# RWKV time-mixing, sparse latent attention and gated feed-forward in one trunk

A Trainium2 kernel in Tile, and a series of changes to it. Each change is traced through the code, then its result is given.

The kernel carries 1024 tokens in two halves of 512 through an RWKV layer, feed-forward layers and a sparse attention layer, with the main projections done as three matmuls over high and low parts. In `rwkv_proj` a key loop, a value loop and a receptance loop each walk eight 128-feature blocks, and `k_rest` turns each key block into its parts of the spilled arrays `bkd`, `vad` and `nsd`. The generators `tinv_dve` read `nsd` back and invert 32 × 32 triangular blocks on the Vector engine, and `tinv_merge` joins them with small matmuls; the hooks `between` and `betweenv` advance this work inside the projection loops. Tiles of one tag share a fixed number of slots, and a tile keeps its slot until its last access. Dependencies between instructions follow from the order in which the code touches each tile, so a reader waits only for writes that stand before it in the code.

## The inputs

The reference program's inputs, by name, type and shape:

~~~text
x: float32 [1, 1024, 1024]
c: float32 [1, 1024]
ada_w: float32 [2, 1024, 6144]
ada_b: float32 [2, 6144]
ln_g: float32 [2, 2, 1024]
ln_b: float32 [2, 2, 1024]
ffn_w_in: float32 [2, 1024, 5632]
ffn_w_out: float32 [2, 2816, 1024]
rwkv_mu: float32 [1, 6, 1024]
rwkv_w_rkv: float32 [1, 3, 1024, 1024]
rwkv_w0: float32 [1, 1024]
rwkv_w1: float32 [1, 1024, 64]
rwkv_w2: float32 [1, 64, 1024]
rwkv_a0: float32 [1, 1024]
rwkv_a1: float32 [1, 1024, 64]
rwkv_a2: float32 [1, 64, 1024]
rwkv_v0: float32 [0, 1024]
rwkv_v1: float32 [0, 1024, 32]
rwkv_v2: float32 [0, 32, 1024]
rwkv_g1: float32 [1, 1024, 160]
rwkv_g2: float32 [1, 160, 1024]
rwkv_k_k: float32 [1, 1024]
rwkv_k_a: float32 [1, 1024]
rwkv_r_k: float32 [1, 16, 64]
rwkv_lnx_g: float32 [1, 1024]
rwkv_lnx_b: float32 [1, 1024]
rwkv_w_out: float32 [1, 1024, 1024]
dsa_w_in: float32 [1, 1024, 1736]
dsa_kv_norm: float32 [1, 128]
dsa_w_uk: float32 [1, 16, 64, 128]
dsa_w_uv: float32 [1, 16, 128, 64]
dsa_w_out: float32 [1, 1024, 1024]
rel_bias: float32 [32, 16]
~~~

## The kernel

This version passes the check below. Parts that the changes do not touch are left out, as marked.

~~~python
import math
from contextlib import ExitStack
import numpy as np
import concourse.bass as bass
import concourse.tile as tile
from concourse import mybir
from concourse._compat import with_exitstack
F32 = mybir.dt.float32
F32R = mybir.dt.float32r
BF16 = mybir.dt.bfloat16
I32 = mybir.dt.int32
I16 = mybir.dt.int16
AF = mybir.ActivationFunctionType
OP = mybir.AluOpType
AX = mybir.AxisListType
PSUM = bass.MemoryType.PSUM
P = 128
T = 1024
D = 1024
KT = D // P
HN = 512
NTT = HN // P
FH = 2816
FT = FH // P
LAG = 2
KAPPA = math.exp(-0.5)
ALPHA = 4.0 ** 0.25
LN_EPS = 1e-5
GN_EPS = 64e-5
RMS_EPS = 1e-6
NEG = -1.0e30
LOWEST = -3.0e38
TOPK = 256
C_ID, C_CEN, C_M, C_M64, C_RST, C_CS, C_CN, C_BLK, C_E4 = 0, 128, 256, 512, 576, 640, 768, 896, 1024
C_ALL = 1025
def constants():
    a = np.zeros((P, C_ALL), np.float32)
    p = np.arange(P)
    a[:, C_ID:C_ID + P] = np.eye(P)
    a[:, C_CEN:C_CEN + P] = np.eye(P) - (p[:, None] // 64 == p[None, :] // 64) / 64.0
    s, t = p % 64, np.arange(64)
    for e in range(2):
        krow = (p // 64) != e
        a[:, C_M + e * 64:C_M + e * 64 + 64] = (s[:, None] < t[None, :]) & krow[:, None]
        a[:, C_M + 128 + e * 64:C_M + 192 + e * 64] = s[:, None] <= t[None, :]
    a[:, C_M64:C_M64 + 64] = s[:, None] > t[None, :]
    a[:, C_RST:C_RST + 64] = (t != 0)[None, :]
    a[:, C_CS:C_CS + P] = np.where(p[None, :] <= p[:, None], 0.0, LOWEST)
    a[:, C_CN:C_CN + P] = np.where(p[None, :] <= p[:, None], 0.0, NEG)
    a[:, C_BLK:C_BLK + P] = p[:, None] // 64 == p[None, :] // 64
    a[0:P:32, C_E4] = 1.0
    oh = np.zeros((32, 384), np.float32)
    for i in range(384):
        n = 255 - i
        if 0 <= n <= 127:
            if n < 16:
                bk = n
            else:
                bk = min(31, 16 + int(np.float32(np.log(np.float32(n / 16.0))) / math.log(8.0) * 16))
            oh[bk, i] += 1.0
            oh[31, i] -= 1.0
    return a, oh
def dap(ap, off, dims):
    return bass.AP(tensor=ap.tensor, offset=ap.offset + off, ap=[list(d) for d in dims])
@with_exitstack
def trunk(ctx, tc, a, out):
    nc = tc.nc
    S = ctx.enter_context
    def pool(st, name, bufs=1, space=None, side=None):
        kw = {} if space is None else {"space": space}
        if side:
            kw["side"] = side
        return st.enter_context(tc.tile_pool(name=name, bufs=bufs, reuse_waits="tile", **kw))
    cp = pool(ctx, "const")
    wp = pool(ctx, "w")
    cur = []
    def banks(st, name, **bufs):
        cur.append((pool(st, name, space=PSUM), bufs))
        st.callback(cur.pop)
    def psx(tag):
        p, bufs = cur[-1]
        return p.tile([P, 512], F32, tag=tag, bufs=bufs[tag], name="ps" + tag)
    psg, pst, psu = (lambda: psx("g")), (lambda: psx("t")), (lambda: psx("u"))
    quad = lambda: [psg(), psg(), psg(), psx("x")]
    mm = nc.tensor.matmul
    V = nc.vector
    A = nc.scalar
    G = nc.gpsimd
    dma = nc.sync.dma_start
    def act(o, i, f=AF.Identity, **kw):
        return A.activation(o, i, f, **kw)
    lastv = [None]
    def sub(eng, lo, x, hi):
        i = eng.tensor_tensor(lo, x, hi.bitcast(F32), op=OP.subtract)
        if eng is V:
            lastv[0] = i
    def hilo(hi, lo, x, eng=G):
        V.tensor_scalar(hi, x, 1.0, None, op0=OP.mult)
        sub(eng, lo, x, hi)
    def gmul(o, x, y):
        G.tensor_tensor(o, x, y, op=OP.mult)
    cst = cp.tile([P, C_ALL], F32, name="cst")
    dma(cst, a["cst"])
    ident = cst[:, C_ID:C_ID + P]
    e4 = cst[:, C_E4:C_E4 + 1]
    NV1, NV2 = 104, 112
    vf = cp.tile([P, NV1 + NV2 + 48], F32, name="vf")
    modf = cp.tile([P, 2, 48], F32, name="modf")
    sa = ExitStack()
    banks(sa, "psA", t=2, u=1, g=2, l=3)
    with ExitStack() as st:
        p0 = pool(st, "p0")
        r1 = p0.tile([P, P], F32, name="r1")
        r2 = p0.tile([P, P], F32, name="r2")
        r3 = p0.tile([P, P], F32, name="r3")
        n = 0
        for nm in ("rwkv_mu", "rwkv_w0", "rwkv_a0", "rwkv_k_k", "rwkv_k_a", "rwkv_r_k", "rwkv_lnx_g", "rwkv_lnx_b"):
            k = 48 if nm == "rwkv_mu" else 8
            if nm in ("rwkv_lnx_g", "rwkv_lnx_b"):
                for b in range(2):
                    dma(r1[n:n + k, 64 * b:64 * b + 64], dap(a[nm], P * b, [[256, 4], [64, 2], [1, 64]]))
            else:
                dma(r1[n:n + k, :], dap(a[nm], 0, [[P, k], [1, P]]))
            n += k
        dma(r2[0:32, :], dap(a["ln_g"], 0, [[P, 32], [1, P]]))
        dma(r2[32:64, :], dap(a["ln_b"], 0, [[P, 32], [1, P]]))
        dma(r2[64:112, :], dap(a["ada_b"], 0, [[P, 48], [1, P]]))
        dma(r3[0:48, :], dap(a["ada_b"], 6 * D, [[P, 48], [1, P]]))
        c8 = p0.tile([8, P], F32, name="c8")
        dma(c8, dap(a["c"], 0, [[P, 8], [1, P]]))
        s8 = p0.tile([8, P], F32, name="s8")
# ... lines 132 to 138 left out
        csr = cp.tile([P, 8, 32], F32, name="csr")
# ... lines 140 to 145 left out
    ommu = cp.tile([P, 48], F32, name="ommu")
    V.tensor_scalar(ommu, mu, -1.0, 1.0, op0=OP.mult, op1=OP.add)
    omka = cp.tile([P, 8], F32, name="omka")
    V.tensor_scalar(omka, kav, -1.0, 1.0, op0=OP.mult, op1=OP.add)
    ones = cp.tile([P, 1], F32, name="ones")
    V.memset(ones, 1.0)
    mhalf = cp.tile([P, 8], F32, name="mhalf")
    V.memset(mhalf, -0.5)
    gne = cp.tile([P, 1], F32, name="gne")
    V.memset(gne, GN_EPS)
    blk = cst[:, C_BLK:C_BLK + P]
    low = [V, V, G]
    def wst():
        return wp.tile([P, 1024], F32, tag="wst", bufs=3, name="wst")
    def split(st, n=1024, step=512):
        hi, lo = [], []
        for c in range(0, n, step):
            m = min(step, n - c)
            h_ = wp.tile([P, 512], F32R, tag="whi", bufs=6, name="whi")
            l_ = wp.tile([P, 512], F32R, tag="wlo", bufs=6, name="wlo")
            A.copy(h_[:, :m], st[:, c:c + m])
            sub(low[0], l_[:, :m], st[:, c:c + m], h_[:, :m])
            low.append(low.pop(0))
            hi.append(h_)
            lo.append(l_)
        return hi, lo
    def wcols(w, off, ld, ncol=P):
        st = wst()
        dma(st[:, :KT * ncol].rearrange("p (k n) -> p k n", n=ncol), dap(w, off, [[ld, P], [P * ld, KT], [1, ncol]]))
        kp = 512 // ncol
        hi, lo = split(st, KT * ncol, kp * ncol)
        v = lambda t: [t[k // kp][:, k % kp * ncol:k % kp * ncol + ncol] for k in range(KT)]
        return v(hi), v(lo)
    def wrows(w, k0, nk, col, ld, perm=False):
        st = wst()
        st3 = st[:, :nk * 512].rearrange("p (k n) -> p k n", n=512)
        if perm:
            for b in range(2):
                dma(st3[64 * b:64 * b + 64], dap(w, (k0 + b) * P * ld + col, [[ld, 64], [64 * ld, 2], [1, 512]]))
        else:
            dma(st3, dap(w, k0 * P * ld + col, [[ld, P], [P * ld, nk], [1, 512]]))
        hi, lo = split(st, nk * 512)
        return hi, lo
    def mm3(o, lh, ll, rh, rl, first, last):
        mm(o, lh, rh, start=first, stop=False)
        mm(o, lh, rl, start=False, stop=False)
        mm(o, ll, rh, start=False, stop=last)
    bank = ["g"]
    def proj_fm(w, off, ld, xhi, xlo, ncol=P, c=slice(0, 512)):
        wh, wl = wcols(w, off, ld, ncol)
        o = psx(bank[0])
        for k in range(KT):
            mm3(o[:ncol, c], wh[k], wl[k], xhi[k][:, c], xlo[k][:, c], k == 0, k == KT - 1)
        return o
    modd = [tc.dram_tile([48, P], F32, name=f"modd{l}") for l in range(2)]
    def ada(l, j0, j1, stage, tmp):
        for j in range(j0, j1):
            o = psx("l")
            for k2 in range(4):
                st = stage()
                dma(st.rearrange("p (k n) -> p k n", n=512),
                    dap(a["ada_w"], l * D * 6 * D + 2 * k2 * P * 6 * D + j * 512, [[6 * D, P], [P * 6 * D, 2], [1, 512]]))
                for i in range(2):
                    k = 2 * k2 + i
                    q = 32 * (k % 4)
                    mm(o[q:q + 32, :], csr[:, k, :], st[:, i * 512:i * 512 + 512], start=k < 4, stop=k >= 4,
                       skip_group_check=True)
                if k2 < 3:
                    yield
            pm = tmp()
            A.copy(pm, o)
            mp = pst()
            for i in range(4):
                mm(mp[:, i:i + 1], pm[:, i * P:(i + 1) * P], e4, start=i == 0, stop=True, skip_group_check=True)
            V.tensor_tensor(modf[:, l, j * 4:j * 4 + 4], mp[:, 0:4], adb[l][:, j * 4:j * 4 + 4], op=OP.add)
            yield
    def take(gen, n=1000):
        for _ in range(n):
            if next(gen, gen) is gen:
                return
    es = [slice(0, 64), slice(64, 128)]
    def weave(ga, na, gb, nb):
        ia = ib = 0
        while ga or gb:
            if ga and (not gb or ia * nb <= ib * na):
                ia += 1
                ga = None if next(ga, ga) is ga else ga
            else:
                ib += 1
                gb = None if next(gb, gb) is gb else gb
# ... lines 236 to 251 left out
    def ada_done(l, tmp):
        pt = pst()
        nc.tensor.transpose(pt[:48, :P], modf[:, l, :], ident)
        r = tmp()[:48, :P]
        V.tensor_copy(r, pt[:48, :P])
        dma(modd[l], r)
    hsc = cp.tile([P, 4, 8], F32, name="hsc")
    hbi = cp.tile([P, 4, 8], F32, name="hbi")
    def hin_vec(l, s):
        i = 2 * l + s
        sh = modf[:, l, 24 * s:24 * s + 8]
        sc = modf[:, l, 24 * s + 8:24 * s + 16]
        if i == 0:
            V.tensor_scalar(hsc[:, 0, :], sc, 1.0, None, op0=OP.add)
            V.tensor_copy(hbi[:, 0, :], sh)
        else:
            pl, p_s = (i - 1) // 2, (i - 1) % 2
            V.scalar_tensor_tensor(hsc[:, i, :], sc, 1.0, lng(pl, p_s), op0=OP.add, op1=OP.mult)
            V.scalar_tensor_tensor(hbi[:, i, :], sc, 1.0, lnb(pl, p_s), op0=OP.add, op1=OP.mult)
            V.tensor_tensor(hbi[:, i, :], hbi[:, i, :], sh, op=OP.add)
    BW = 384
    bsd = tc.dram_tile([16, P * (BW + 1)], F32, name="bsd")
    def bias_table():
        st = wst()
        rb_, oh_, gr = st[0:32, 0:16], st[0:32, 128:512], st[0:16, 512:896]
        dma(rb_, a["rel_bias"])
        dma(oh_, a["onehot"])
        o = pst()
        mm(o[:16, 0:BW], rb_, oh_, start=True, stop=True)
        V.tensor_copy(gr, o[:16, 0:BW])
        dma(bsd.rearrange("h (q i) -> h q i", i=BW + 1)[:, :, 0:BW], gr[:, None, :].to_broadcast([16, P, BW]))
    with ExitStack() as st:
        ta = pool(st, "ada0")
        take(ada(0, 0, 4, lambda: ta.tile([P, D], F32, tag="ast", bufs=12, name="ast"),
                 lambda: ta.tile([P, 512], F32, tag="pm", bufs=2, name="pm")))
# ... lines 287 to 299 left out
    f1 = cp.tile([P, KT, 16], F32, name="f1")
    f2 = cp.tile([P, KT, 16], F32, name="f2")
    hcar = cp.tile([P, KT], F32, name="hcar")
    def ptile(p1, tag="tmp", bufs=7):
        return p1.tile([P, HN], F32, tag=tag, bufs=bufs, name=tag)
    def mixer(hf, p1, h):
        def mix(m, ft):
            t = ptile(p1)
            act(t, h[ft][:, 1:513], scale=ommu[:, m * 8 + ft:m * 8 + ft + 1])
            V.scalar_tensor_tensor(t, h[ft][:, 0:512], mu[:, m * 8 + ft:m * 8 + ft + 1], t, op0=OP.mult, op1=OP.add)
            return t
        return mix
    def rwkv_head(hf, p1, res):
        h = [p1.tile([P, 513], F32, tag="h", bufs=8, name="h") for _ in range(KT)]
# ... lines 314 to 338 left out
        lr = lambda: p1.tile([P, 1024], F32, tag="lr", bufs=2, name="lr")
# ... lines 340 to 344 left out
        gb_ = p1.tile([P, KT, 32], F32, tag="lr2", name="lr2")
# ... lines 346 to 367 left out
        yield
    def rwkv_proj(hf, p1, head, between, betweenv):
        tmp = lambda tag="tmp", bufs=7: ptile(p1, tag, bufs)
        h, tw, w2 = head
        mix = mixer(hf, p1, h)
        def mix2(m):
            hi, lo = [], []
            for ft in range(KT):
                t = mix(m, ft)
                hi.append(p1.tile([P, HN], F32R, tag="xs", bufs=20, name="xs"))
                lo.append(p1.tile([P, HN], F32R, tag="xs", bufs=20, name="xs"))
                hilo(hi[ft], lo[ft], t, V if ft % 3 == 2 else G)
            return hi, lo
        dd, av = [], []
        rstb = cst[:, None, C_RST:C_RST + 64].to_broadcast([P, 8, 64])
        rst = tmp("rst", 1)
        V.tensor_copy(rst.rearrange("p (c t) -> p c t", t=64), rstb)
        def low_rank_out():
            for ft in range(KT):
                o = psg()
                mm(o, w2[0:64, ft * P:(ft + 1) * P], tw[0:64, :], start=True, stop=True)
                sg = tmp()
                act(sg, o, AF.Sigmoid, bias=w0[:, ft:ft + 1])
                o = psg()
                mm(o, w2[64:128, ft * P:(ft + 1) * P], tw[64:128, :], start=True, stop=True)
                av.append(p1.tile([P, HN], F32, tag="ak", bufs=16, name="av"))
                act(av[ft], o, AF.Sigmoid, bias=a0[:, ft:ft + 1])
                cs = tmp()
                V.tensor_tensor_scan(cs, rst, sg, 0.0, op0=OP.mult, op1=OP.add)
                c3 = cs.rearrange("p (c t) -> p c t", t=64)
                d = p1.tile([P, 8, 65], F32, tag="d", bufs=8, name="d")
                V.tensor_tensor(d[:, :, 1:65], c3, c3[:, :, 31:32].to_broadcast([P, 8, 64]), op=OP.subtract)
                V.tensor_scalar(d[:, :, 0], c3[:, :, 31], -1.0, None, op0=OP.mult)
                dd.append(d)
        def spill(arr, t):
            if arr in "bk":
                for e in range(2):
                    dma(bkd[hf][64 * e:64 * e + 64, spill.ft, "bk".index(arr) ^ e, :], t[64 * e:64 * e + 64, :])
            else:
                dma(vad[hf][:, "var".index(arr), spill.ft, :], t)
        v3 = lambda t: t.rearrange("p (c t) -> p c t", t=64)
        xh, xl = mix2(1)
        low_rank_out()
        kt, rn = [], []
        def k_rest(ft):
            spill.ft = ft
            kkn = rn[ft]
            act(kkn, kkn, AF.Ln)
            act(kkn, kkn, AF.Exp, scale=-0.5)
            em = p1.tile([P, 8, 65], F32, tag="em", bufs=2, name="em")
            act(em, dd[ft], AF.Exp, scale=KAPPA)
            act(dd[ft], dd[ft], AF.Exp, scale=-KAPPA)
            V.tensor_copy(f1[:, ft, hf * 8:hf * 8 + 8], dd[ft][:, :, 64])
            V.tensor_copy(f2[:, ft, hf * 8:hf * 8 + 8], em[:, :, 0])
            V.scalar_tensor_tensor(kkn, kt[ft], kkv[:, ft:ft + 1], kkn, op0=OP.mult, op1=OP.mult)
            at = tmp("sp", 4)
            V.scalar_tensor_tensor(v3(at), v3(kkn), -1.0, dd[ft][:, :, 0:64], op0=OP.mult, op1=OP.mult)
            spill("a", at)
            V.tensor_tensor(kkn, kkn, av[ft], op=OP.mult)
            bt = tmp("sp", 4)
            V.tensor_tensor(v3(bt), v3(kkn), em[:, :, 1:65], op=OP.mult)
            spill("b", bt)
            G.tensor_scalar(av[ft], av[ft], kav[:, ft:ft + 1], omka[:, ft:ft + 1], op0=OP.mult, op1=OP.add)
            gmul(kt[ft], kt[ft], av[ft])
            k2 = tmp("sp", 4)
            gmul(v3(k2), v3(kt[ft]), em[:, :, 1:65])
            spill("k", k2)
            en = tmp("en", 2)
            for e in range(2):
                r0 = 64 * e
                o = pst()
                for c in range(8):
                    mm(o[r0:r0 + 64, c * 64:c * 64 + 64], at[r0:r0 + 64, c * 64:c * 64 + 64],
                       bt[r0:r0 + 64, c * 64:c * 64 + 64], start=c == 0, stop=True, skip_group_check=True)
                V.tensor_tensor(v3(en)[r0:r0 + 64], v3(o)[r0:r0 + 64],
                                cst[r0:r0 + 64, None, C_M64:C_M64 + 64].to_broadcast([64, 8, 64]), op=OP.mult)
            dma(nsd[hf][ft], en)
        for ft in range(KT):
            o = proj_fm(a["rwkv_w_rkv"], D * D + ft * P, D, xh, xl)
            kt.append(p1.tile([P, HN], F32, tag="ak", bufs=16, name="kt"))
            A.copy(kt[ft], o)
            sq = tmp()
            act(sq, o, AF.Square, scale=kkv[:, ft:ft + 1])
            o = psu()
            mm(o, blk, sq, start=True, stop=True)
            rn.append(tmp())
            V.tensor_scalar(rn[ft], o, 1e-24, None, op0=OP.max)
            between(ft)
            if ft >= LAG:
                k_rest(ft - LAG)
        for ft in range(KT - LAG, KT):
            k_rest(ft)
        xh, xl = mix2(2)
        for ft in range(KT):
            o = proj_fm(a["rwkv_w_rkv"], 2 * D * D + ft * P, D, xh, xl)
            vt = tmp("sp", 4)
            A.copy(vt, o)
            spill.ft = ft
            spill("v", vt)
            betweenv(ft)
        xh, xl = mix2(0)
        for ft in range(KT):
            spill.ft = ft
            vt = tmp()
            dma(vt, vad[hf][:, 0, ft, :])
            o = proj_fm(a["rwkv_w_rkv"], ft * P, D, xh, xl)
            rt = tmp("sp", 4)
            V.tensor_tensor(v3(rt), v3(o), dd[ft][:, :, 1:65], op=OP.mult)
            spill("r", rt)
            rk = tmp()
            V.scalar_tensor_tensor(rk, o, rkv[:, ft:ft + 1], kt[ft], op0=OP.mult, op1=OP.mult)
            o = psu()
            mm(o, blk, rk, start=True, stop=True)
            V.tensor_tensor(vt, vt, o, op=OP.mult)
            for e in range(2):
                dma(bod[hf][64 * (ft % 2):64 * (ft % 2) + 64, ft // 2 * 2 + e, :], vt[64 * e:64 * e + 64, :])
            between(8 + ft)
        between(16)
    def tinv_dve(hf, tp):
        for b in range(2):
            n_ = tp.tile([P, 32, 32], F32, tag="tn", name="tn")
            x_ = tp.tile([P, 32, 32], F32, tag="tx", name="tx")
            for c in range(8):
                dma(n_[16 * c:16 * c + 16], dap(nsd[hf], b * (32 * HN + 32) + c * 64, [[64 * HN, 16], [HN, 32], [1, 32]]))
            V.memset(x_, 0.0)
            V.memset(x_.rearrange("p a b -> p (a b)")[:, 0:1024:33], 1.0)
            for s in range(31):
                m = 31 - s
                t_ = tp.tile([P, 256], F32, tag="tt", bufs=1, name="tt")
                tv = t_[:, :m * (s + 1)].rearrange("p (t j) -> p t j", j=s + 1)
                V.tensor_tensor(tv, n_[:, s + 1:32, s, None].to_broadcast([P, m, s + 1]),
                                x_[:, s, None, 0:s + 1].to_broadcast([P, m, s + 1]), op=OP.mult)
                V.tensor_tensor(x_[:, s + 1:32, 0:s + 1], x_[:, s + 1:32, 0:s + 1], tv, op=OP.add)
                yield
            if b == 0:
                dma(t1d[hf], x_)
            xt = tp.tile([P, 32, 32], F32, tag="tn", name="tn")
            V.tensor_copy(xt, x_.rearrange("p t j -> p j t"))
            dma(dap(tsd[hf], b * (32 * 64 + 32), [[4096, P], [64, 32], [1, 32]]), xt)
            yield
    def tinv_merge(hf, g, tp):
        n1, t1, t2 = (tp.tile([P, 8, 32], F32, tag=f"m{i}", name=f"m{i}") for i in range(3))
        qs = [slice(32 * q, 32 * q + 32) for q in range(4)]
        for q in range(4):
            uq = g * 32 + q * 8
            dma(n1[qs[q]], dap(nsd[hf], (uq % 16 * 64 + 32) * HN + uq // 16 * 64, [[HN, 32], [64 * HN, 8], [1, 32]]))
            dma(t1[qs[q]], dap(t1d[hf], uq * 1024, [[32, 32], [1024, 8], [1, 32]]))
            dma(t2[qs[q]], dap(tsd[hf], uq * 4096 + 32 * 64 + 32, [[64, 32], [4096, 8], [1, 32]]))
        for lh in (n1, t1):
            r_ = tp.tile([P, 8, 32], F32, tag="mr", bufs=2, name="mr")
            for q in range(4):
                o = pst()
                for u in range(8):
                    mm(o[qs[q], u * 32:u * 32 + 32], lh[qs[q], u, :], t2[qs[q], u, :], start=True, stop=True)
                A.copy(r_[qs[q]].rearrange("p a b -> p (a b)"), o[qs[q], :256])
            t2 = r_
        for q in range(4):
            dma(dap(tsd[hf], (g * 32 + q * 8) * 4096 + 32, [[64, 32], [4096, 8], [1, 32]]), r_[qs[q]])
    with ExitStack() as st:
        zp = pool(st, "zp")
        zz = zp.tile([P, 1024], F32, name="zz")
        V.memset(zz, 0.0)
        for hf in range(2):
            dma(dap(tsd[hf], 32 * 64, [[4096, P], [64, 32], [1, 32]]), zz.rearrange("p (a b) -> p a b", b=32))
    with ExitStack() as st:
        tpA = pool(st, "tinvA")
        p1 = pool(st, "proj")
        heads = [[], []]
        hg = [rwkv_head(hf, p1, heads[hf]) for hf in range(2)]
        ti = [tinv_dve(hf, tpA) for hf in range(2)]
        tmp_ = lambda: ptile(p1)
        ad = ada(0, 4, 12, wst, tmp_)
        def betweenv(i):
            take(ti[1], 4)
            if i % 2:
                tinv_merge(0, i // 2, tpA)
        def between0(i):
            if i == 0:
                bias_table()
            if i < 8:
                take(ad, 2)
            if 8 <= i < 16:
                take(hg[1], 1)
        def between1(i):
            if i < 8:
                take(ti[0], 9)
                take(ad, 2)
            elif i == 8:
                take(ad)
                ada_done(0, tmp_)
                hin_vec(0, 1)
            elif i < 16:
                take(ti[1], 9)
            else:
                take(ti[1])
        take(hg[0])
        rwkv_proj(0, p1, heads[0], between0, lambda i: take(ti[0], 0))
        take(hg[1])
        low[:] = [V, G]
        rwkv_proj(1, p1, heads[1], between1, betweenv)
    sa.close()
    low[:] = [V, V, G]
    sb = ExitStack()
    banks(sb, "psB", t=2, u=2, g=2, o=2)
    gbp = pool(ctx, "gb")
    def ln_tiles(l, s, big):
        g = gbp.tile([P, D], F32, tag="G", name="G")
        dma(g, dap(modd[l], (24 * s + 16) * P, [[0, P], [1, D]]))
        if 2 * l + s == 0:
            return g, None, None
        i = 2 * l + s - 1
        lg, lb = big(), big()
        dma(lg, dap(a["ln_g"], i * D, [[0, P], [1, D]]))
        dma(lb, dap(a["ln_b"], i * D, [[0, P], [1, D]]))
        V.tensor_scalar(lg, lg, ALPHA, None, op0=OP.mult)
        V.tensor_scalar(lb, lb, ALPHA, None, op0=OP.mult)
        return g, lg, lb
    def resid(l, s, hf, tt, lnt, r=None):
        held = r is not None
        if not held:
            r = rp[0].tile([P, D], F32, tag="R", bufs=2 if l + s == 0 else 4, name="R")
        i = 2 * l + s
        if i == 0:
            dma(r, a["x"][0, hf * HN + tt * P:hf * HN + tt * P + P, :])
            V.tensor_scalar(r, r, ALPHA, None, op0=OP.mult)
        else:
            if not held:
                dma(r, zd[i - 1][hf][tt * P:tt * P + P, :])
            G.tensor_tensor(r, r, lnt[1], op=OP.mult)
            G.tensor_tensor(r, r, lnt[2], op=OP.add)
        return r
    def evac_y(r, o, n, lnt, tp):
        t = tp()
        V.scalar_tensor_tensor(t, lnt[0][:, n * 512:n * 512 + 512], 1.0, o, op0=OP.add, op1=OP.mult)
        V.tensor_tensor(r[:, n * 512:n * 512 + 512], r[:, n * 512:n * 512 + 512], t, op=OP.add)
    def layernorm(l, s, hf, tt, r, tp):
        st6 = tp.tile([P, 2, 6], F32, tag="st6", bufs=2, name="st6")
        for n in range(2):
            V.bn_stats(st6[:, n, :], r[:, n * 512:n * 512 + 512])
        mv = tp.tile([P, 4], F32, tag="mv", bufs=2, name="mv")
        V.bn_aggr(mv[:, 0:2], st6)
        V.tensor_scalar(mv[:, 1:2], mv[:, 1:2], LN_EPS, None, op0=OP.add)
        G.tensor_tensor(mv[:, 2:3], mv[:, 1:2], mhalf[:, 0:1], op=OP.pow)
        V.scalar_tensor_tensor(mv[:, 3:4], mv[:, 0:1], -1.0, mv[:, 2:3], op0=OP.mult, op1=OP.mult)
        act(r, r, scale=mv[:, 2:3], bias=mv[:, 3:4])
        i = 2 * l + s
        if i == 2:
            pass
        elif i < 3:
            dma(zd[i][hf][tt * P:tt * P + P, :], r)
        else:
            V.tensor_tensor(r, r, fin[0], op=OP.mult)
            V.tensor_tensor(r, r, fin[1], op=OP.add)
            dma(out[0, hf * HN + tt * P:hf * HN + tt * P + P, :], r)
    fin = []
    def out_pair(w, l, s, hf, q, xh, xl, c, lnt, rr, tp, bk, perm=False):
        c = [slice(c + i * P, c + i * P + P) for i in range(2)]
        for n in range(2):
            o = [psx(b) for b in bk[n]]
            for k2 in range(KT // 2):
                wh, wl = wrows(w, 2 * k2, 2, n * 512, D, perm)
                for i in range(2):
                    for j in range(2):
                        k = 2 * k2 + j
                        mm3(o[i], xh[k][:, c[i]], xl[k][:, c[i]], wh[j], wl[j], k == 0, k == KT - 1)
                yield
            for i in range(2):
                evac_y(rr[2 * q + i], o[i], n, lnt, lambda: tp.tile([P, 512], F32, tag="yt", bufs=2, name="yt"))
# ... lines 636 to 638 left out
    def hint():
        return hp.tile([P, HN], F32R, tag="hin", bufs=16, name="hin")
    def big():
        return bp.tile([P, D], F32, tag="z4", bufs=8, name="z4")
    def hin_prep(i, hf, zt=None):
# ... lines 644 to 649 left out
        for ft in range(KT):
# ... lines 651 to 653 left out
            t = bp.tile([P, HN], F32, tag="hf32", bufs=2, name="hf32")
# ... lines 655 to 660 left out
    def hin_pair(i, q, zt, hi, lo):
        for f0 in range(0, KT, 2):
            pt = pst()
            for f in range(2):
                for j in range(2):
                    nc.tensor.transpose(pt[:, (2 * f + j) * P:(2 * f + j + 1) * P], zt[2 * q + j][:, (f0 + f) * P:(f0 + f + 1) * P], ident)
            for f in range(2):
                ft, c, o = f0 + f, slice(q * 256, q * 256 + 256), pt[:, f * 256:f * 256 + 256]
                t = bp.tile([P, HN], F32, tag="hf32", bufs=2, name="hf32")[:, 0:256]
                act(hi[ft][:, c], o, scale=hsc[:, i, ft:ft + 1], bias=hbi[:, i, ft:ft + 1])
                V.tensor_scalar(t, o, hsc[:, i, ft:ft + 1], hbi[:, i, ft:ft + 1], op0=OP.mult, op1=OP.add)
                V.tensor_tensor(lo[ft][:, c], t, hi[ft][:, c].bitcast(F32), op=OP.subtract)
    with ExitStack() as st:
# ... lines 674 to 677 left out
        yq_tile = lambda: p2.tile([P, KT, 256], F32, tag="yq", bufs=2, name="yq")
        yqs = {0: yq_tile()}
        ct = [(pc.tile([P, KT, 2, 64], F32, name=f"ctbk{i}"), pc.tile([P, KT, 64], F32, name=f"ctv{i}"),
               pc.tile([P, 2, KT, 2, 64], F32, name=f"ctar{i}")) for i in range(2)]
        ttp = [pc.tile([P, KT, 2, 64], F32, name=f"ttp{i}") for i in range(2)]
        uv = [pc.tile([P, 2, KT, 64], F32, name=f"uv{i}") for i in range(2)]
# ... lines 684 to 688 left out
        s_cur = pc.tile([P, KT, 64], F32, tag="S", bufs=2, name="S")
        V.memset(s_cur, 0.0)
        mask2 = cst[:, None, C_M:C_M + 256].to_broadcast([P, 2, 256])
        def load_chunk(hf, c):
            (cbk, cv, car), tt_ = ct[c % 2], ttp[c % 2]
            t = slice(c * 64, c * 64 + 64)
            fl = lambda v: v.rearrange("p a f t -> p (a f) t")
            dma(fl(cbk), fl(bkd[hf][:, :, :, t]))
            dma(cv, vad[hf][:, 0, :, t])
            for e in range(2):
                dma(fl(car[64 * e:64 * e + 64, :, :, e, :]), fl(vad[hf][64 * e:64 * e + 64, 1:3, :, t]))
            for e in range(2):
                last = dma(tt_[64 * e:64 * e + 64, :, e, :], dap(tsd[hf], (c * 16 + e) * 4096, [[64, 64], [2 * 4096, KT], [1, 64]]))
            return last
        def pre_chunk(hf, c):
            (cbk, cv, car), w_ = ct[c % 2], uv[c % 2]
            g1 = []
            for p in range(0, KT, 2):
# ... lines 707 to 711 left out
                g = pc.tile([P, 2, 256], F32, tag="g1", bufs=8, name="g1")
# ... lines 713 to 715 left out
            for p in range(0, KT, 4):
# ... lines 717 to 719 left out
                b = pc.tile([P, 4, 2, 64], F32, tag="bk", bufs=4, name="bk")
# ... lines 721 to 723 left out
            for p in range(KT):
                for e in range(2):
                    r0 = 64 * (1 - e)
                    mm(o[r0:r0 + 64, p * 64:p * 64 + 64], cv[:, p, :], cst[:, C_CEN + 64 * e:C_CEN + 64 * e + 64],
                       start=True, stop=True)
            for e in range(2):
# ... lines 730 to 732 left out
        def chain_chunk(hf, c, g1, bk, yq, state):
# ... lines 734 to 744 left out
            zs = pc.tile([P, KT, 64], F32, tag="zs", bufs=2, name="zs")
# ... lines 746 to 753 left out
            if gc < 15:
# ... lines 755 to 758 left out
                s_new = pc.tile([P, KT, 64], F32, tag="S", bufs=2, name="S")
                fac = pc.tile([P, KT], F32, tag="fac", bufs=2, name="fac")
# ... lines 761 to 773 left out
        def norm(o, y3):
            sq = p2.tile([P, KT, 64], F32, tag="sq", bufs=1, name="sq")
            act(sq.rearrange("p a i -> p (a i)"), o, AF.Square)
            rv = p2.tile([P, KT], F32, tag="rv", bufs=2, name="rv")
# ... lines 778 to 780 left out
            yn = p2.tile([P, KT, 64], F32, tag="yn", bufs=1, name="yn")
# ... lines 782 to 786 left out
        def post_q(hf, q, yq, oh, ol):
            t0 = q * 256
            sg = p2.tile([P, 256], F32, tag="sg", bufs=2, name="sg")
            sg2 = p2.tile([32, 256], F32, tag="sg2", bufs=1, name="sg2")
# ... lines 791 to 796 left out
            for ft in range(KT):
                if ft % 2 == 0:
                    bo = p2.tile([P, 2, 256], F32, tag="bo", bufs=3, name="bo")
# ... lines 800 to 803 left out
                r2 = p2.tile([P, 256], F32, tag="r2", bufs=2, name="r2")
                V.scalar_tensor_tensor(r2, yq[:, ft, :], lxg[:, ft:ft + 1], bo[:, ft % 2, :], op0=OP.mult, op1=OP.add)
                V.scalar_tensor_tensor(r2, r2, lxb[:, ft:ft + 1], o, op0=OP.add, op1=OP.mult)
                oh.append(p2.tile([P, 256], F32R, tag="oq", bufs=16, name="oq"))
                ol.append(p2.tile([P, 256], F32R, tag="oq", bufs=16, name="oq"))
# ... lines 809 to 812 left out
        def tail(hf, q, yq):
            oh, ol = [], []
            yield from post_q(hf, q, yq, oh, ol)
            if q == 0:
                lnt[hf] = ln_tiles(0, 0, None)
            rr = {2 * q + i: resid(0, 0, hf, 2 * q + i, lnt[hf]) for i in range(2)}
            yield from out_pair(a["rwkv_w_out"], 0, 0, hf, q, oh, ol, 0, lnt[hf], rr, p2, ("oo", "oo"), True)
# ... lines 820 to 822 left out
        def back(n=1, keep=0):
            with tc.issue_after(gate[0].ins):
                for _ in range(n):
                    while len(bg) > keep and next(bg[0], bg) is bg:
                        bg.pop(0)
# ... lines 828 to 831 left out
        for gc in range(17):
# ... lines 833 to 841 left out
            if gc == 16:
# ... lines 843 to 846 left out
                zt = [rz.tile([P, D], F32, tag="R", bufs=4, name="R") for _ in range(NTT)]
# ... lines 848 to 868 left out
    FG = ((0, 8), (8, 15), (15, 22))
    NPAIR = 5
    def ffn(l, hfs, zt, step=lambda gate: None, x=None, pairs=False):
        with ExitStack() as st:
            tp = pool(st, f"ffn{l}{hfs[0]}")
            yt = lambda: tp.tile([P, 512], F32, tag="yt", bufs=2, name="yt")
            win, wo = a["ffn_w_in"], a["ffn_w_out"]
            bi, bo_ = l * D * 2 * FH, l * FH * D
            def gate_up(j, c, h_, l_):
                og = proj_fm(win, bi + j * P, 2 * FH, *x, c=c)
                sl = tp.tile([P, HN], F32, tag="sl", bufs=2, name="sl")
                act(sl[:, c], og[:, c], AF.Silu)
                ou = proj_fm(win, bi + FH + j * P, 2 * FH, *x, c=c)
                V.tensor_tensor(sl[:, c], sl[:, c], ou[:, c], op=OP.mult)
                hilo(h_[:, c], l_[:, c], sl[:, c], V)
            for hf in hfs:
                for g, (j0, j1) in enumerate(FG):
                    hh, hl = [], []
                    hid = lambda: tp.tile([P, HN], F32R, tag="hid", bufs=16, name="hid")
# ... lines 888 to 940 left out
    LDW = 1736
# ... lines 942 to 945 left out
    with kw:
        ak = pool(kw, "attkeep")
        ckvh = ak.tile([P, 8, P], F32R, name="ckvh")
        ckvl = ak.tile([P, 8, P], F32R, name="ckvl")
        ckh = ak.tile([P, T], F32R, name="ckh")
        ckl = ak.tile([P, T], F32R, name="ckl")
        msk = {}
        for b in range(2, 8):
            msk[b] = ak.tile([P, (b + 1) * P], F32, name=f"sc{b}")
        msk[0] = cst[:, C_CN:C_CN + P]
        msk[1] = ak.tile([P, 256], F32, name="mk1")
        V.memset(msk[1][:, 0:128], 0.0)
        V.tensor_copy(msk[1][:, 128:256], cst[:, C_CN:C_CN + P])
        EV = (9, 3)
        def dsa_proj(hf, tp, kih, kil, kvn, step):
            xh, xl = hin_prep(2, hf)
            dt = lambda: tp.tile([P, HN], F32, tag="dt", bufs=3, name="dt")
# ... lines 963 to 969 left out
            wt = tp.tile([P, HN], F32, tag="wt", name="wt")
# ... lines 971 to 974 left out
            wix = tp.tile([P, 32], F32, tag="wix", bufs=2, name="wix")
            V.tensor_copy(wix, pt[:, 0:32])
            qi = []
            for i in range(4):
                o = proj_fm(win, 1152 + i * P, LDW, xh, xl)
                h_ = tp.tile([P, HN], F32R, tag="qi", bufs=8, name="qi")
                l_ = tp.tile([P, HN], F32R, tag="qi", bufs=8, name="qi")
# ... lines 982 to 984 left out
            def latent():
# ... lines 986 to 991 left out
                st_ = tp.tile([P, 12], F32, tag="rms", bufs=2, name="rms")
                jk = tp.tile([P, P], F32, tag="jk", bufs=2, name="jk")
# ... lines 994 to 1009 left out
            def query(ft):
                o = proj_fm(win, ft * P, LDW, xh, xl)
                t = dt()
                A.copy(t, o)
                dma(qd[hf][ft], t)
                step(t)
# ... lines 1016 to 1018 left out
            for b in range(hf * 4, hf * 4 + 4):
# ... lines 1020 to 1024 left out
                for h in range(8):
# ... lines 1026 to 1030 left out
                    for s0, s1 in zip(cut, cut[1:]):
                        o = psg()
                        mm3(o[:, :s1 - s0], qh, ql, kih[r0:r0 + 64, s0:s1], kil[r0:r0 + 64, s0:s1], True, True)
                        rl = tp.tile([P, 512], F32, tag="rl", bufs=3, name="rl")
                        act(rl[:, :s1 - s0], o[:, :s1 - s0], AF.Relu)
                        if h == 0:
                            e_ = min(s1, n - P)
                            V.tensor_scalar(msk[b][:, s0:e_], rl[:, :e_ - s0], wcol, None, op0=OP.mult)
                            if s1 == n:
                                V.scalar_tensor_tensor(msk[b][:, n - P:n], rl[:, n - P - s0:n - s0], wcol,
                                                       cst[:, C_CS:C_CS + P], op0=OP.mult, op1=OP.add)
                        else:
                            V.scalar_tensor_tensor(msk[b][:, s0:s1], rl[:, :s1 - s0], wcol, msk[b][:, s0:s1], op0=OP.mult, op1=OP.add)
# ... lines 1044 to 1047 left out
        def topk(hf):
            bl = [b for b in range(hf * 4, hf * 4 + 4) if b >= 2]
            n = len(bl)
            key, fl, cd, gi = (ak.tile([P, n], I32, tag=f"{nm}{hf}", name=nm) for nm in ("key", "fl", "cd", "gi"))
            ct_ = ak.tile([P, n], F32, tag=f"ct{hf}", name="ct_")
# ... lines 1053 to 1069 left out
            def count(src):
                for i, b in enumerate(bl):
                    w = (b + 1) * P
                    V.tensor_scalar(jb[:, :w], src[i], cf[:, i:i + 1], 0.0, op0=OP.is_ge, op1=OP.add, accum_out=ct_[:, i:i + 1])
# ... lines 1074 to 1107 left out
        def hook(gen, per=1, first=True):
            if first:
                next(gen)
            def step(gate):
                with tc.issue_after(lastv[0].ins):
                    take(gen, per)
            return step
        def attention(hf):
            with ExitStack() as st:
# ... lines 1117 to 1119 left out
                def load_q(p):
                    q = tp.tile([P, HN], F32, tag="at", bufs=1, name="at")
                    dma(q, qd[hf][p])
                    qh = tp.tile([P, HN], F32R, tag="qh", bufs=2, name="qh")
                    ql = tp.tile([P, HN], F32R, tag="ql", bufs=2, name="ql")
                    hilo(qh, ql, q)
                    return qh, ql
                def finish(p, rb, oT):
                    rbf = rb.rearrange("p a b -> p (a b)")
                    V.tensor_tensor(rbf, rbf, oT, op=OP.mult)
                    oh.append(hint())
                    ol.append(hint())
                    hilo(oh[p], ol[p], rbf)
                q_, end = load_q(0), None
                for p in range(KT):
                    qh, ql = q_
                    uk = tp.tile([P, P], F32, tag="uk", bufs=1, name="uk")
                    dma(uk, dap(a["dsa_w_uk"], p * P * P, [[P, P], [1, P]]))
                    ukh = tp.tile([P, P], F32R, tag="ukh", bufs=2, name="ukh")
                    ukl = tp.tile([P, P], F32R, tag="ukl", bufs=2, name="ukl")
                    A.copy(ukh, uk)
                    V.tensor_tensor(ukl, uk, ukh.bitcast(F32), op=OP.subtract)
                    uvw = tp.tile([P, 2, 64], F32, tag="uvw", bufs=2, name="uvw")
                    dma(uvw, dap(a["dsa_w_uv"], 2 * p * P * 64, [[64, P], [P * 64, 2], [1, 64]]))
                    bias = tp.tile([P, 2, 256], F32, tag="bias", bufs=2, name="bias")
                    dma(bias, dap(bsd, 2 * p * P * (BW + 1) + 127, [[BW, P], [P * (BW + 1), 2], [1, 256]]))
                    sm = tp.tile([P, 16], F32, tag="sm", bufs=2, name="sm")
                    for e in range(2):
# ... lines 1148 to 1152 left out
                        lh = tp.tile([P, HN], F32R, tag="lh", bufs=2, name="lh")
                        ll = tp.tile([P, HN], F32R, tag="ll", bufs=2, name="ll")
# ... lines 1155 to 1157 left out
                        for bi in range(4):
# ... lines 1159 to 1162 left out
                            mb = tp.tile([P, 256], F32, tag="mb", bufs=3, name="mb")
                            G.tensor_tensor(mb[:, 256 - w:], msk[b][:, n - w:n], bias[:, e, 256 - w:], op=OP.add)
                            lg = big()
                            mx = tp.tile([P, 4], F32, tag="mx", bufs=8, name="mx")
# ... lines 1167 to 1184 left out
                        for s in range(nb[3]):
# ... lines 1186 to 1189 left out
                            ph = tp.tile([P, 512], F32R, tag="ph", bufs=2, name="ph")
                            pl = tp.tile([P, 512], F32R, tag="pl", bufs=2, name="pl")
# ... lines 1192 to 1203 left out
                        ols = tp.tile([P, HN], F32, tag="ols", bufs=1, name="ols")
# ... lines 1205 to 1209 left out
                    rc = tp.tile([8, P], F32, tag="rc", bufs=1, name="rc")
                    V.tensor_copy(rc, pt[:8, :P])
                    dma(rcd[hf][p], rc)
                    rb = tp.tile([P, 4, P], F32, tag="rb", name="rb")
# ... lines 1214 to 1217 left out
            with ExitStack() as st:
# ... lines 1219 to 1221 left out
                for q in range(2):
                    take(out_pair(a["dsa_w_out"], 1, 0, hf, q, oh, ol, q * 256, lnt, rr, tp, ("gg", "gx")))
                return rr, (oh, ol)
        with ExitStack() as st:
            tp = pool(st, "dsaproj")
            kvn = tp.tile([P, P], F32, name="kvn")
            dma(kvn, dap(a["dsa_kv_norm"], 0, [[0, P], [1, P]]))
            kih = tp.tile([P, T], F32R, name="kih")
            kil = tp.tile([P, T], F32R, name="kil")
# ... lines 1231 to 1246 left out
_INS = ['x', 'c', 'ada_w', 'ada_b', 'ln_g', 'ln_b', 'ffn_w_in', 'ffn_w_out', 'rwkv_mu', 'rwkv_w_rkv', 'rwkv_w0', 'rwkv_w1',
        'rwkv_w2', 'rwkv_a0', 'rwkv_a1', 'rwkv_a2', 'rwkv_g1', 'rwkv_g2', 'rwkv_k_k', 'rwkv_k_a', 'rwkv_r_k', 'rwkv_lnx_g',
        'rwkv_lnx_b', 'rwkv_w_out', 'dsa_w_in', 'dsa_kv_norm', 'dsa_w_uk', 'dsa_w_uv', 'dsa_w_out', 'rel_bias']
def kernel(**inputs):
# ... lines 1251 to 1255 left out
    for name in _INS:
        arrays[name] = np.ascontiguousarray(inputs[name])
    arrays["cst"], arrays["onehot"] = constants()
    named = {}
    for name, v in arrays.items():
        named[f"in_{name}_dram"] = v
        args[name] = nc.dram_tensor(f"in_{name}_dram", v.shape, mybir.dt.from_np(v.dtype), kind="ExternalInput").ap()
    out = nc.dram_tensor("out_0_dram", (1, T, D), F32, kind="ExternalOutput").ap()
# ... lines 1264 to 1268 left out
~~~

## The check

Each version is built for the chip and then run in the instruction-level simulator with its race detector on. The run must end, and the outputs must be finite and agree with the reference within bounds. A version can fail by a data race (a PSUM bank conflict among them), a semaphore race, a deadlock, NaN or inf, wrong values, a read of memory that it has not written, or a refusal by the build. The simulator fills memory that was never written with NaN and refuses most reads of bytes that still belong to an earlier tile. Tile gives a tile its slot at its first write; tiles of one tag take their slots in the order in which the code first writes them, while other ready work may be reordered; a deadlock over slots is found when the kernel is built.

## Change 1, to the kernel above

~~~diff
--- before.py
+++ after.py
@@ -22,7 +22,7 @@
 NTT = HN // P
 FH = 2816
 FT = FH // P
-LAG = 2
+LAG = 4
 KAPPA = math.exp(-0.5)
 ALPHA = 4.0 ** 0.25
 LN_EPS = 1e-5
@@ -455,11 +455,11 @@
             between(ft)
             if ft >= LAG:
                 k_rest(ft - LAG)
-        for ft in range(KT - LAG, KT):
-            k_rest(ft)
         xh, xl = mix2(2)
         for ft in range(KT):
             o = proj_fm(a["rwkv_w_rkv"], 2 * D * D + ft * P, D, xh, xl)
+            if ft < LAG:
+                k_rest(KT - LAG + ft)
             vt = tmp("sp", 4)
             A.copy(vt, o)
             spill.ft = ft
~~~

The change raises `LAG` from 2 to 4 and moves the last `LAG` calls of `k_rest` into the value loop, after `proj_fm`, leaving `betweenv` alone. Two things are to be checked: whether the `tmp` slots suffice for the `rn` tiles held across `mix2(2)`, and whether all of `nsd[1]` is written before `betweenv` first advances `ti[1]`.

With `LAG = 4` the key loop runs `k_rest(0)` to `k_rest(3)`, so `rn[4]` to `rn[7]` hold four of the seven `tmp` slots during `mix2(2)`. Each of the eight `mix` tiles takes one of the other three and returns it after the two reads in `hilo`. The value loop itself draws `sp`, `em` and `en` tiles, so nothing that frees an `rn` tile waits for a `tmp` slot. The slots suffice.

`tinv_dve(1)` opens with eight DMAs from `nsd[1]` over `[[64 * HN, 16], [HN, 32], [1, 32]]`. Sixteen steps of 64 rows span 1024 rows, which reaches every one of the eight 128-row blocks.

In the second half, value iteration 0 calls `k_rest(4)`, which stores block 4, and then `betweenv(0)`, whose `take(ti[1], 4)` traces those DMAs. Blocks 5, 6 and 7 are stored in iterations 1, 2 and 3, behind the reads. Each of these eight gathers thus fetches six of its sixteen heads from DRAM that nothing has written, and a chip would likewise invert stale bytes.

Verdict: it produces NaN or inf.

Result: the version produced NaN or inf.

~~~text
NonfiniteError: nsd1_235 has 6144 nan elements, 37.5%
~~~

## Change 2, to the kernel above

~~~diff
--- before.py
+++ after.py
@@ -22,7 +22,7 @@
 NTT = HN // P
 FH = 2816
 FT = FH // P
-LAG = 2
+LAG = 4
 KAPPA = math.exp(-0.5)
 ALPHA = 4.0 ** 0.25
 LN_EPS = 1e-5
@@ -460,6 +460,8 @@
         xh, xl = mix2(2)
         for ft in range(KT):
             o = proj_fm(a["rwkv_w_rkv"], 2 * D * D + ft * P, D, xh, xl)
+            if ft < LAG:
+                k_rest(KT - LAG + ft)
             vt = tmp("sp", 4)
             A.copy(vt, o)
             spill.ft = ft
@@ -538,7 +540,8 @@
         tmp_ = lambda: ptile(p1)
         ad = ada(0, 4, 12, wst, tmp_)
         def betweenv(i):
-            take(ti[1], 4)
+            if i >= LAG:
+                take(ti[1], 6)
             if i % 2:
                 tinv_merge(0, i // 2, tpA)
         def between0(i):
~~~

The change raises `LAG` to 4, adds `k_rest` calls to the value loop beside the existing loop before `mix2(2)`, and starts `ti[1]` in `betweenv` at `i >= LAG`. Two things are to be checked: whether each `k_rest(ft)` finds `rn[ft]`, `dd[ft]`, `av[ft]` and `kt[ft]` live and not yet transformed, and whether `nsd[1]` is complete when `ti[1]` starts.

The key loop runs `k_rest(0)` to `k_rest(3)`, the kept loop runs `k_rest(4)` to `k_rest(7)`, and value iterations 0 to 3 run `k_rest(4)` to `k_rest(7)` again. A tile stays live until its last access, so `rn[4]` to `rn[7]` keep four `tmp` slots through `mix2(2)` and the second call finds them live.

Their contents are no longer sums of squares. `V.tensor_scalar(rn[ft], o, 1e-24, None, op0=OP.max)` made them positive for the first `act(kkn, kkn, AF.Ln)`. That first call then wrote `kt[ft]` times `kkv` times the inverse norm into `kkn`, and multiplied it by the sigmoid `av[ft]`. A key projection has both signs, so the second `Ln` takes logarithms of negative numbers and yields NaN, already in the first half. `dd[ft]` is also exponentiated twice and `av[ft]` and `kt[ft]` rescaled twice, but those lines stand behind the `Ln`.

For `nsd[1]`, blocks 0 to 7 are stored before `mix2(2)`, blocks 4 to 7 are rewritten in iterations 0 to 3, and `ti[1]` starts at `i = 4`. That order is complete; the rewritten contents are not usable.

Verdict: it produces NaN or inf.

Result: the version produced NaN or inf.

~~~text
NonfiniteError: dt.float32@tmp_928_set:[[512, 128], [1, 512]]_acted has 33031 nan elements, 50.40130615234375%
~~~

## Change 3, to the kernel above

~~~diff
--- before.py
+++ after.py
@@ -31,13 +31,13 @@
 NEG = -1.0e30
 LOWEST = -3.0e38
 TOPK = 256
-C_ID, C_CEN, C_M, C_M64, C_RST, C_CS, C_CN, C_BLK, C_E4 = 0, 128, 256, 512, 576, 640, 768, 896, 1024
-C_ALL = 1025
+C_ID, C_CEN, C_M, C_M64, C_RST, C_CS, C_CN, C_BLK, C_E4 = 0, 128, 192, 448, 512, 576, 704, 832, 960
+C_ALL = 961
 def constants():
     a = np.zeros((P, C_ALL), np.float32)
     p = np.arange(P)
     a[:, C_ID:C_ID + P] = np.eye(P)
-    a[:, C_CEN:C_CEN + P] = np.eye(P) - (p[:, None] // 64 == p[None, :] // 64) / 64.0
+    a[:, C_CEN:C_CEN + 64] = (p[:, None] % 64 == np.arange(64)[None, :]) - 1 / 64.0
     s, t = p % 64, np.arange(64)
     for e in range(2):
         krow = (p // 64) != e
@@ -455,11 +455,11 @@
             between(ft)
             if ft >= LAG:
                 k_rest(ft - LAG)
-        for ft in range(KT - LAG, KT):
-            k_rest(ft)
         xh, xl = mix2(2)
         for ft in range(KT):
             o = proj_fm(a["rwkv_w_rkv"], 2 * D * D + ft * P, D, xh, xl)
+            if ft < LAG:
+                k_rest(KT - LAG + ft)
             vt = tmp("sp", 4)
             A.copy(vt, o)
             spill.ft = ft
@@ -538,7 +538,8 @@
         tmp_ = lambda: ptile(p1)
         ad = ada(0, 4, 12, wst, tmp_)
         def betweenv(i):
-            take(ti[1], 4)
+            if i >= LAG:
+                take(ti[1], 6)
             if i % 2:
                 tinv_merge(0, i // 2, tpA)
         def between0(i):
~~~

The change narrows the centring block of `cst` to 64 columns, shifts later offsets, moves the last `k_rest` calls into the value loop, and starts `ti[1]` at `i >= LAG`. Two things are to be checked: whether the `C_CEN + 64 * e` slices in `pre_chunk` give each head its own centring matrix, and whether `nsd[1]` is fully written before `ti[1]` reads it.

The old block had 128 columns, and columns `64 * e` to `64 * e + 63` were zero on the other head's rows. The new block has 64 columns, 128 to 191, and `p[:, None] % 64` repeats the pattern on both row groups. `pre_chunk` still multiplies `cv[:, p, :]`, whose 128 partitions hold both heads, by `cst[:, C_CEN + 64 * e:C_CEN + 64 * e + 64]`.

A matmul computes `lhsT.T @ rhs` (the Trainium skill, "TensorE: Matmul & The Clock Gate"), so it sums over all 128 partitions. For `e = 0` the result is head 0's centred value plus head 1's. For `e = 1` the slice is columns 192 to 255, which now begin `C_M`: ones where `s < t` on rows 64 to 127. Head 1 gets partial sums over its features. Both are finite and wrong for every pair `p` of every chunk.

`LAG` is still 2, so `k_rest(6)` and `k_rest(7)` run in value iterations 0 and 1, and `betweenv` first advances `ti[1]` at `i = 2`. All eight blocks of `nsd[1]` are stored before that gather, and this place holds. The output is finite but wrong.

Verdict: it gives wrong values.

Result: the version gave wrong values.

~~~text
output 0 (1, 1024, 1024): relative error 1.264e+00 (under 2e-2 is asked for); farthest at (0, 589, 411): -4.587469100952148 for 3.9091999530792236
~~~

## Change 4, to the kernel above

~~~diff
--- before.py
+++ after.py
@@ -22,7 +22,7 @@
 NTT = HN // P
 FH = 2816
 FT = FH // P
-LAG = 2
+LAG = 4
 KAPPA = math.exp(-0.5)
 ALPHA = 4.0 ** 0.25
 LN_EPS = 1e-5
@@ -455,11 +455,11 @@
             between(ft)
             if ft >= LAG:
                 k_rest(ft - LAG)
-        for ft in range(KT - LAG, KT):
-            k_rest(ft)
         xh, xl = mix2(2)
         for ft in range(KT):
             o = proj_fm(a["rwkv_w_rkv"], 2 * D * D + ft * P, D, xh, xl)
+            if ft < LAG:
+                k_rest(KT - LAG + ft)
             vt = tmp("sp", 4)
             A.copy(vt, o)
             spill.ft = ft
@@ -538,7 +538,8 @@
         tmp_ = lambda: ptile(p1)
         ad = ada(0, 4, 12, wst, tmp_)
         def betweenv(i):
-            take(ti[1], 4)
+            if i >= LAG:
+                take(ti[1], 6)
             if i % 2:
                 tinv_merge(0, i // 2, tpA)
         def between0(i):
~~~

The change raises `LAG` to 4, moves the last four `k_rest` calls into the value loop, and makes `betweenv` advance `ti[1]` by six steps from `i >= LAG`. Two things are to be checked: whether every `nsd[1]` block is written before `ti[1]` first reads it, and whether seven `tmp` slots suffice while `rn` tiles stay live through `ada` and `mix2(2)`.

`tinv_dve(1)` reads all sixteen heads of `nsd[1]` in each of its opening DMAs, so it needs blocks 0 to 7. `k_rest(0)` to `k_rest(3)` store four in the key loop, and value iterations 0 to 3 call `k_rest(4)` to `k_rest(7)`, each before `betweenv(ft)`. `betweenv` leaves `ti[1]` alone until `i = 4`, and `between1` touches it only from `i = 9`. All eight stores precede the first gather. Four calls of 6 and seven of 9 give 87 steps, and the generator ends at its 65th.

In key iteration `ft`, `rn[ft-4]` to `rn[ft]` are five tiles, `sq` is a sixth and `pm` from `ada` a seventh, against seven slots. Matmuls free `sq` and `pm`, and `k_rest(ft - LAG)` frees one `rn`. In `mix2(2)` four `rn` tiles are held and the `mix` tiles rotate through three slots, freed by `hilo`. The value loop draws `sp`, `em` and `en` instead, at most four `sp` tiles an iteration against four slots.

The bank `o` stays held across `k_rest`, which uses only `pst()` banks, and `spill.ft = ft` is set again before `spill("v", vt)`.

Verdict: it passes the check.

Result: the version passed the check.
